# A change to a kernel

A Trainium2 kernel in raw Bass. Each change is traced through the code before it is run; then its result is given, and at the end why.

## The inputs

From the reference program:

~~~python
D_MODEL = 1024
BATCH = 1
SEQ = 1024
DEPTH = 1
HEAD_DIM = 64
SWA_Q_HEADS = 8
SWA_KV_HEADS = 2
SWA_WINDOW = 128
DIL_HEADS = 4
DIL_PAIRS = ((128, 1), (512, 4), (2048, 16))
MEM_HEADS = 4
MEM_LEN = 256
BLOCK = 128
ROPE_THETA = 10000.0
LN_EPS = 1e-5
RMS_EPS = 1e-6
DEEPNORM_ALPHA = (2 * DEPTH) ** 0.25
DEEPNORM_BETA = (8 * DEPTH) ** -0.25
W_A = SWA_Q_HEADS * HEAD_DIM
W_KV_A = SWA_KV_HEADS * HEAD_DIM
W_B = DIL_HEADS * HEAD_DIM
W_C = MEM_HEADS * HEAD_DIM
D_MIX = W_A + W_B + W_C
IN_SPLITS = (W_A, W_KV_A, W_KV_A, W_B, W_B, W_B, W_C, D_MIX)
D_IN = sum(IN_SPLITS)
kernel_name = "hymba_swa_sink_dilated_mem_deepnorm"
_drawn_inputs = setup_inputs
def setup_inputs(seed: int = 0) -> dict:
    key = jax.random.key(seed)
    ks = jax.random.split(key, 10)
    x = jax.random.normal(ks[0], (BATCH, SEQ, D_MODEL), jnp.float32)
    mem = jax.random.normal(ks[1], (BATCH, MEM_LEN, D_MODEL), jnp.float32)
    w_in = jax.random.normal(ks[2], (DEPTH, D_MODEL, D_IN), jnp.float32) * D_MODEL ** -0.5
    b_in = 0.02 * jax.random.normal(ks[3], (DEPTH, D_IN), jnp.float32)
    w_mem = jax.random.normal(ks[4], (DEPTH, D_MODEL, 2 * W_C), jnp.float32) * D_MODEL ** -0.5
    attn_sinks = 0.5 * jax.random.normal(ks[5], (DEPTH, SWA_Q_HEADS), jnp.float32)
    g_branch = 1.0 + 0.05 * jax.random.normal(ks[6], (DEPTH, D_MIX), jnp.float32)
    w_out = (jax.random.normal(ks[7], (DEPTH, D_MIX, D_MODEL), jnp.float32)
             * D_MIX ** -0.5 * DEEPNORM_BETA)
    ln_gain = 1.0 + 0.05 * jax.random.normal(ks[8], (DEPTH, D_MODEL), jnp.float32)
    ln_bias = 0.02 * jax.random.normal(ks[9], (DEPTH, D_MODEL), jnp.float32)
    return {"x": x, "mem": mem, "w_in": w_in, "b_in": b_in, "w_mem": w_mem,
            "attn_sinks": attn_sinks, "g_branch": g_branch, "w_out": w_out,
            "ln_gain": ln_gain, "ln_bias": ln_bias}
def setup_inputs(seed=0):
    import zlib
    import numpy as np
    out = dict(_drawn_inputs(seed))
    spreads = {}
    factors = {'attn_sinks': 8.0, 'g_branch': 3.866, 'ln_bias': 2.858}
    for name, (base, spread) in spreads.items():
        noise = np.random.default_rng([zlib.crc32(name.encode()), seed]).standard_normal(out[name].shape)
        drawn = base * np.exp(spread * noise) if base else spread * noise
        out[name] = __import__('jax').numpy.asarray(drawn.astype(out[name].dtype))
    for name, factor in factors.items():
        out[name] = (out[name] * factor).astype(out[name].dtype)
    return out
~~~

## The kernel

This version passes the check below. Parts that the changes do not touch are left out, as marked.

~~~python
from contextlib import ExitStack
import numpy as np
import concourse.bass as bass
from concourse import mybir
F32 = mybir.dt.float32
F32R = mybir.dt.float32r
ALU = mybir.AluOpType
ACT = mybir.ActivationFunctionType
AX = mybir.AxisListType
P = 128
SEQ = 1024
DM = 1024
MEM = 256
NB = SEQ // P
NBM = MEM // P
KT = DM // P
HD = 64
# ... lines 18 to 21 left out
PAIRS = ((128, 1), (512, 4), (2048, 16))
DEPTH = 1
ALPHA = float((2 * DEPTH) ** 0.25)
RMS_EPS = 1e-6
LN_EPS = 1e-5
SCALE = HD ** -0.5
MASKED = -1e30
# ... lines 29 to 35 stand in the diff
COL_KB, COL_VB = COL_QB + W_B, COL_QB + 2 * W_B
COL_QC = COL_VB + W_B
COL_Z = COL_QC + W_C
QKV = COL_Z
FT = (W_A + W_B + W_C) // P
GROUP = 4
TURNED = ("mk", "qc", "kb", "q")
# ... lines 43 to 46 left out
def units():
    out = []
    for i in range(NB):
# ... lines 50 to 53 left out
        if i < NB - 1:
# ... lines 55 to 58 left out
UNITS = units()
UB = len(UNITS) // NB
CLASSES, CP = 4, P // 4
# ... lines 62 to 74 left out
BRANCHES = ((0, W_A), (W_A, W_B), (W_A + W_B, W_C))
BRANCH_TILES = [list(range(lo // P, (lo + n) // P)) for lo, n in BRANCHES]
OUT_ITERATIONS = (7, 7, 7, 7, 8, 9, 5, 4)
OUT_AT = [LAST_TILE_AT + 5]
for i in range(1, NB):
    OUT_AT.append(max(OUT_AT[-1] + OUT_ITERATIONS[i - 1], UB * (i + 1) + (6 if i < NB - 1 else 1)))
def branch_done(i, j):
    return max(u for u, unit in enumerate(UNITS) if unit[0] == "abc"[j] and unit[1] == i) + 4
RMS_AT = {(i, j): max(OUT_AT[i] - 6 + j, branch_done(i, j)) for i in range(1, NB - 1) for j in range(3)}
RMS_AT.update({(0, j): OUT_AT[0] - before for j, before in enumerate((7, 4, 0))})
RMS_AT.update({(NB - 1, j): branch_done(NB - 1, j) for j in range(3)})
Y_AT = {key: v + (1 if key[0] == NB - 1 else 2) for key, v in RMS_AT.items()}
YSPLIT_AT = {key: v if key[0] == NB - 1 else v + 2 for key, v in Y_AT.items()}
BY_BRANCH = (0, NB - 1)
RES_AT = [{i: OUT_AT[i] + (n if i in BY_BRANCH else -(-n // 2)) - 1 for i, n in enumerate(OUT_ITERATIONS)},
          {i: OUT_AT[i] + n for i, n in enumerate(OUT_ITERATIONS)}]
STATS_AT = RES_AT[1]
NORM_AT = {i: v + 1 for i, v in RES_AT[1].items()}
NORM_AT[NB - 2] = YSPLIT_AT[NB - 1, 2]
# ... lines 94 to 96 left out
def halves_at(v):
    n, step = divmod(v, GATE_ITERATIONS)
    if v in (LAST_TILE_AT + 3, LAST_TILE_AT + 4):
        return [v - LAST_TILE_AT - 3 + GATES - 2]
    return [n] if step == GATE_ITERATIONS - 1 and 0 <= n < GATES - 2 else []
FAR_VALUES_AT = 6
GATE_LOAD_AT = [4 * f - 4 for f in range(FT)]
WO_LOAD_AT = [LAST_TILE_AT + part // 2 for k in range(FT) for part, made in enumerate(LAST_TILE) if (1, k) in made]
def stage_at(v, table):
    return [key for key, at in sorted(table.items()) if at == v]
def wo_tiles(v):
# ... lines 108 to 115 stand in the diff
    return NBM if of_mem else NB
def query_heads(u):
    kind, i, h0, heads, _ = UNITS[u]
    g, h = {"a": divmod(h0, GROUP), "b": (2, h0), "c": (3, h0)}[kind]
    return i, g, slice(h, h + heads)
def key_chunks(u):
# ... lines 122 to 126 left out
    return [(c, min(c + HALF, nk * P)) for c in range(0, nk * P, HALF)]
# ... lines 128 to 135 left out
def turn_tiles(u):
    kind, _, _, heads, nk = UNITS[u]
    if kind == "b":
        if far_tiles(u):
            dense = nk - far_tiles(u)
            return [HALF + (n - dense) * P for n in range(dense + len(far_groups(u)))]
# ... lines 142 to 153 left out
class Plan:
    def __init__(self):
        self.chunks = chunks()
        self.jobs = [(c, i) for c, (kind, of_mem, _, _) in enumerate(self.chunks) if c
                     for i in range(job_blocks(kind, of_mem))]
        self.last_job = {c: max(n for n, j in enumerate(self.jobs) if j[0] == c)
                         for c in range(1, len(self.chunks))}
        self.key_jobs = [n for n, (c, _) in enumerate(self.jobs) if self.chunks[c][0] == "kva"]
        self.turned = [n for n, (c, _) in enumerate(self.jobs) if self.chunks[c][0] in TURNED]
# ... lines 163 to 167 left out
        wide, narrow = [], []
        for what, n in self.steps:
            (narrow if what == "keys" else wide).append((what, n))
# ... lines 171 to 181 left out
        self.wide = {key: n for n, key in enumerate(wide)}
# ... lines 183 to 191 left out
def layer(nc, x, x_t, mem_t, w_qkv, w_gate, w_mem, b_in, sinks, g_branch, w_out, ln_gain, ln_bias,
          b_turned, ident_d, rope_d, cos_d, sin_d, mask_a_d, pick_d, sides_d, mask_b_d, q_spill, kb_spill, mk_spill,
          v_spill, out):
    plan = Plan()
    jobs, kinds = plan.jobs, plan.chunks
    n_jobs, n_units = len(jobs), len(UNITS)
    with ExitStack() as ctx:
# ... lines 199 to 206 left out
        wo_in, ln_in = [sem(f"wo_in{k}") for k in range(FT)], sem("ln_in")
# ... lines 208 to 211 left out
        res_in = [sem(f"res_in{s}") for s in range(2)]
        stored = [sem(f"stored{s}") for s in range(2)]
        wide_full, narrow_full = sem("wide_full"), sem("narrow_full")
        gate_full, x_used, out_full = sem("gate_full"), sem("x_used"), sem("out_full")
# ... lines 216 to 235 left out
        res_sum, ln_part, ln_stats = sem("res_sum"), sem("ln_part"), sem("ln_stats")
        ln_logged, ln_rstd_ready, ln_shift_ready = sem("ln_logged"), sem("ln_rstd_ready"), sem("ln_shift_ready")
        normed, gained, finished = sem("normed"), sem("gained"), sem("finished")
        centred, finished_dve = sem("centred"), sem("finished_dve")
# ... lines 240 to 277 left out
        r_s = Region(4 * nbytes(DM))
        slot = [r_z.base, r_z.base + 2 * nbytes(KT, C), r_s.base]
        w_hi = [at(f"w_hi{s}", [P, KT, C], F32R, o) for s, o in enumerate(slot)]
        w_raw = [at(f"w_raw{s}", [P, KT, C], F32, o + nbytes(KT, C)) for s, o in enumerate(slot)]
        w_lo = [at(f"w_lo{s}", [P, KT, C], F32R, o + nbytes(KT, C)) for s, o in enumerate(slot)]
        gate = [r_s.base + s * 2 * nbytes(KT, P) for s in range(2)]
        g_hi = [at(f"g_hi{s}", [P, KT, P], F32R, o) for s, o in enumerate(gate)]
        g_raw = [at(f"g_raw{s}", [P, KT, P], F32, o + nbytes(KT, P)) for s, o in enumerate(gate)]
        g_lo = [at(f"g_lo{s}", [P, KT, P], F32R, o + nbytes(KT, P)) for s, o in enumerate(gate)]
        gain = at("gain", [P, DM], F32, r_s.base)
        bias = at("bias", [P, DM], F32, r_s.base + nbytes(DM))
        res = [at(f"res{s}", [P, DM], F32, r_s.base + (2 + s) * nbytes(DM)) for s in range(2)]
# ... lines 290 to 302 left out
        r_r = Region(nbytes(NB, 2 * HD))
        rope = at("rope", [P, NB, 2 * HD], F32, r_r.base)
        r_e = Region(2 * nbytes(HALF))
        gate_e = [at(f"gate_e{s}", [P, HALF], F32, r_e.base + s * nbytes(HALF)) for s in range(2)]
        turn = at("turn", [P, 4, C], F32, r_e.base)
        r_p = Region(2 * nbytes(HALF))
        pt_at = [r_r.base, r_r.base + nbytes(HALF), r_p.base, r_p.base + nbytes(HALF)]
        prob_t = [at(f"prob_t{s}", [P, HALF], F32, o) for s, o in enumerate(pt_at)]
# ... lines 311 to 315 left out
        def small(name, *shape):
            return at(name, [P, *shape], F32, Region(-(-nbytes(*shape) // 32) * 32).base)
        turn_bias = small("turn_bias", 5, 2)
        z_bias, neg_z_bias = small("z_bias", FT), small("neg_z_bias", FT)
        g_col = small("g_col", FT)
        sink_row = small("sink_row", HA)
        lows, shifts = small("lows", HA // 2, 2, 2), small("shifts", HA // 2, 2, 2)
        mx = small("mx", 2, 2)
        nb = small("nb", 4, 2)
        gap, gap_exp = small("gap", 4, 2), small("gap_exp", 4, 2)
        den_all, rden = small("den_all", 4, 2), small("rden", 4, 2)
        sq = small("sq", 2, 3)
# ... lines 328 to 333 stand in the diff
        narrow = [ctx.enter_context(nc.psum_tensor(f"narrow{b}", [P, HALF], F32)) for b in range(2)]
        long_ps = [ctx.enter_context(nc.psum_tensor(f"long_ps{b}", [P, HALF], F32)) for b in range(2)]
        o_ps = ctx.enter_context(nc.psum_tensor("o_ps", [P, HALF], F32))
        first_ps = [long_ps[0], long_ps[1], o_ps, narrow[1]]
        def f32(ap):
            return ap.bitcast(F32)
        def bank_of(ring, turns, key):
            n = turns[key]
            return n, ring[n % len(ring)]
        def slot_of(c):
            return (c + 2) % 3
        def heads_view(ap, n):
            return ap.rearrange("p (h d) -> p h d", h=n)
        def key_dst(k):
# ... lines 348 to 365 left out
        def query_job(u):
            i, g, _ = query_heads(u)
            c = next(c for c, k in enumerate(kinds) if k[3] == g)
# ... lines 369 to 371 left out
        for u, unit in enumerate(UNITS):
# ... lines 373 to 380 left out
        def scores_turn(u):
            return plan.wide["scores", u, len(key_chunks(u)) - 1]
# ... lines 383 to 386 left out
        def _(sp):
            def load_chunk(c):
                if c == 3:
                    sp.wait_ge(first_full, 4)
                elif c > 3:
                    sp.wait_ge(wide_full, plan.wide["job", plan.last_job[c - 3]] + 1)
                _, of_mem, col, _ = kinds[c]
                src = (w_mem if of_mem else w_qkv)[col // C]
                for h in range(2):
                    k = slice(h * KT // 2, (h + 1) * KT // 2)
                    sp.dma_start(w_raw[slot_of(c)][:, k, :], src[:, k, :])\
                      .then_inc(chunk_in[slot_of(c)][h], 16)
            def load_gate(f):
                if f < 2:
                    sp.wait_ge(wide_full, plan.wide["job", plan.last_job[6]] + 1)
# ... lines 402 to 429 left out
            def store_turned(n):
# ... lines 431 to 433 left out
                for half in range(2):
# ... lines 435 to 438 left out
                    sp.dma_start(dst, f32(spill[m % 2][:, half, :, :])).then_inc(spilled[m % 2], 16)
            def load_turned_keys(n):
                c, i = jobs[n]
                sp.wait_ge(*spills(n))
                for half in range(2):
                    for piece in range(2):
# ... lines 445 to 448 left out
                        else:
                            row = piece * HD + half * HD // 2
                            dst = k_b[row:row + HD // 2, :, i * C:(i + 1) * C]
                            src = kb_spill[i, half, :, cols].rearrange("(h d) t -> d h t", d=HD // 2)
# ... lines 453 to 458 left out
            def load_far_values(c):
                sp.wait_ge(v_far_out, 16)
                of_class = v_spill.rearrange("(r c) d -> c r d", c=CLASSES)[c]
                for g, rows in enumerate((P, P // 2)):
                    sp.dma_start(v_far[0:rows, g, c, :, :].rearrange("p h d -> p (h d)"),
                                 of_class[g * P:g * P + rows]).then_inc(v_far_in, 16)
            def load_queries(u):
# ... lines 466 to 470 left out
                for twin in range(2):
                    if UNITS[u][0] == "c":
# ... lines 473 to 475 left out
                        continue
                    for half in range(2):
                        row = twin * HD + half * HD // 2
                        dst = q_pair[u % QS][row:row + HD // 2, 0:n, :]
                        src = q_spill[i, g, half].rearrange("(h d) t -> d h t", d=HD // 2)[:, heads, :]
# ... lines 481 to 503 left out
                else:
                    sp.wait_ge(gate_full, GATES)
                sp.dma_start(wo_raw[:, k, :], w_out[0, k * P:(k + 1) * P, :]).then_inc(wo_in[k], 16)
            def load_residual(i):
                if i >= 2:
                    sp.wait_ge(stored[i % 2], 16 * (i // 2))
# ... lines 510 to 521 stand in the diff
            for v in range(ITERATIONS + 3):
                if QS <= v + QS - 1 < n_units:
                    load_queries(v + QS - 1)
                if FAR_VALUES_AT <= v < FAR_VALUES_AT + CLASSES:
                    load_far_values(v - FAR_VALUES_AT)
                for f in range(2, FT):
                    if v == GATE_LOAD_AT[f]:
# ... lines 529 to 532 left out
                if v == WO_LOAD_AT[FT - 1]:
                    sp.dma_start(gain[:, :], ln_gain[0].partition_broadcast(P)).then_inc(ln_in, 16)
                    sp.dma_start(bias[:, :], ln_bias[0].partition_broadcast(P)).then_inc(ln_in, 16)
                    load_residual(0)
                    load_residual(1)
                for i in range(NB):
                    if v == NORM_AT[i] + 2:
                        store(i)
                    if v == NORM_AT[i] + 3 and i + 2 < NB:
                        load_residual(i + 2)
            sp.wait_ge(stored[0], 16 * (NB // 2))
            sp.wait_ge(stored[1], 16 * (NB // 2 + 1))
        @block.tensor
        def _(pe):
            def first_chunk():
                s = slot_of(0)
                for k in range(KT):
                    for m, (lo, _) in enumerate(FIRST_PIECES):
                        if lo == k:
                            pe.wait_ge(first_rounded, m + 1)
                            pe.wait_ge(first_split, m + 1)
                    for i in range(NB):
                        if i % (NB // 2) == 0:
                            pe.wait_ge(x_rounded, 2 * k + i // (NB // 2) + 1)
                            pe.wait_ge(x_split, 2 * k + i // (NB // 2) + 1)
                        cols = slice(i * P, (i + 1) * P)
                        dst = first_ps[i // 2][:, (i % 2) * C:(i % 2 + 1) * C]
                        pe.matmul(dst, x_hi[:, k, cols], w_hi[s][:, k, :], start=(k == 0 and i % 2 == 0),
                                  stop=False, skip_group_check=True)
                        pe.matmul(dst, x_hi[:, k, cols], w_lo[s][:, k, :], start=False, stop=False,
                                  skip_group_check=True)
                        mm = pe.matmul(dst, x_lo[:, k, cols], w_hi[s][:, k, :], start=False, stop=(k == KT - 1),
                                       skip_group_check=True)
                        if k == KT - 1 and i % 2:
                            mm.then_inc(first_full, 1)
            def project(n):
                c, i = jobs[n]
                of_mem, s = kinds[c][1], slot_of(c)
                _, bank = bank_of(wide, plan.wide, ("job", n))
# ... lines 572 to 576 left out
                if kinds[c][0] in TURNED:
                    cols = slice(i * C, (i + 1) * C)
                    for half in range(2):
                        dst, f = bank[:, half * C:(half + 1) * C], slice(half * P, (half + 1) * P)
                        for k in range(KT):
# ... lines 582 to 587 left out
                            mm = pe.matmul(dst, w_lo[s][:, k, f], t_hi[:, k, cols], start=False, stop=(k == KT - 1))
                    mm.then_inc(wide_full, 1)
                    return
                cols = slice(i * P, (i + 1) * P)
                for h in range(2):
                    pe.wait_ge(chunk_rounded, 2 * (c - 1) + h + 1)
                    pe.wait_ge(chunk_split, 4 * (c - 1) + 2 * (h + 1))
                    for k in range(h * KT // 2, (h + 1) * KT // 2):
# ... lines 596 to 598 left out
                        mm = pe.matmul(dst, t_lo[:, k, cols], w_hi[s][:, k, :], start=False, stop=(k == KT - 1))
                mm.then_inc(wide_full, 1)
# ... lines 601 to 621 left out
            def last_gate_products(part):
# ... lines 623 to 626 left out
                for h, k in LAST_TILE[part]:
# ... lines 628 to 633 left out
                    mm = pe.matmul(dst, g_lo[f % 2][:, k, :], x_hi[:, k, cols], start=False, stop=(k == KT - 1))
                    if k == KT - 1:
                        mm.then_inc(gate_full, 1)
                    elif h:
                        mm.then_inc(x_used, 1)
            def gate_products(v, part):
# ... lines 640 to 653 left out
                for k in range(share * KT // shares, (share + 1) * KT // shares):
                    pe.matmul(dst, g_hi[f % 2][:, k, :], x_hi[:, k, cols], start=(k == 0), stop=False)
                    pe.matmul(dst, g_hi[f % 2][:, k, :], x_lo[:, k, cols], start=False, stop=False)
                    mm = pe.matmul(dst, g_lo[f % 2][:, k, :], x_hi[:, k, cols], start=False, stop=(k == KT - 1))
                if share == shares - 1:
                    mm.then_inc(gate_full, 1)
            def score(u):
# ... lines 661 to 663 left out
                if u == 0:
                    pe.wait_ge(h_read, n_jobs)
                    pe.wait_ge(turned_keys_in, 64 * (MEM // C + SEQ // C))
                    last = plan.narrow["keys", len(plan.key_jobs) - 1]
                    pe.wait_ge(narrow_read[last % 2], last // 2 + 1)
                if u >= 2:
                    pe.wait_ge(probs_ready, u - 1)
                for c, (lo, hi) in enumerate(key_chunks(u)):
                    _, bank = bank_of(wide, plan.wide, ("scores", u, c))
                    for hh in range(heads):
# ... lines 674 to 677 left out
                        elif kind == "b":
                            dst, keys = bank[:, 0:hi - lo], k_b[:, h, lo:hi]
# ... lines 680 to 682 left out
                        mm = pe.matmul(dst, q[:, hh, P:2 * P], keys, start=False, stop=True)
                    mm.then_inc(wide_full, 1)
            def transpose_probs(u):
                pe.wait_ge(probs_ready, u + 1)
                tiles = turn_tiles(u)
                for c, _ in plan.pt_chunks(u):
# ... lines 689 to 691 left out
                    for j, col in enumerate(tiles[4 * c:4 * c + 4]):
                        t = pe.transpose(bank[:, j * P:(j + 1) * P], prob[u % 2][:, col:col + P], ident[:, :])
                    t.then_inc(narrow_full, 1)
            def times_v(u):
# ... lines 696 to 706 left out
                for hh in range(heads):
                    mine = [(t, col) for h, t, col in value_tiles(u) if h == hh]
                    for t, col in mine:
                        w = plan.pt[u, col // HALF] % 4
                        at_col = hh * VW
                        mm = pe.matmul(o_ps[:, at_col:at_col + VW],
                                       prob_t[w][:, col % HALF:col % HALF + P], v_tile(u, t, hh),
                                       start=(t == mine[0][0]), stop=(t == mine[-1][0] and not groups))
                for g, (_, n) in enumerate(groups):
                    w, h = plan.pt[u, 0] % 4, UNITS[u][2]
                    at_col = (UNITS[u][4] - far_tiles(u) + g) * P
                    for c in range(CLASSES):
                        rows = slice(c * CP, (c + 1) * CP)
                        mm = pe.matmul(o_ps[rows, 0:VW], prob_t[w][0:n * CP, at_col + c * CP:at_col + (c + 1) * CP],
                                       v_far[0:n * CP, g, c, h, :], start=False, stop=(g == len(groups) - 1),
                                       tile_position=(0, c * CP))
                mm.then_inc(pv_done, 1)
            def transpose_y(i, j):
                pe.wait_ge(o_scaled, 3 * i + j + 1)
                n, bank = bank_of(narrow, plan.narrow, ("y", i, j))
                pe.wait_ge(narrow_read[n % 2], n // 2)
                for c, f in enumerate(BRANCH_TILES[j]):
                    t = pe.transpose(bank[:, c * P:(c + 1) * P], qo[:, i % QO, f * P:(f + 1) * P], ident[:, :])
                t.then_inc(narrow_full, 1)
            def out_products(i, v, part):
                order = out_order(i)
# ... lines 733 to 741 stand in the diff
                    if p == 0 and i == 0 and half == 0:
                        pe.wait_ge(wo_split, k + 1)
                    if p == 0 and k == 0 and i == 0:
                        pe.wait_ge(gate_done, GATES - 1 + half)
                    if p == 0 and k == 0 and i > 0:
# ... lines 747 to 755 stand in the diff
                    gate_products(v, part)
                for i in range(NB):
                    if OUT_AT[i] <= v < OUT_AT[i] + OUT_ITERATIONS[i]:
                        out_products(i, v, part)
            filler(0, 0)
            for v in range(ITERATIONS):
# ... lines 762 to 773 left out
        def _(act):
            for m, (lo, hi) in enumerate(FIRST_PIECES):
                act.dma_start(w_raw[slot_of(0)][:, lo:hi, :], w_qkv[COL_VB // C, :, lo:hi, :])\
                   .then_inc(first_in[m], 16)
            nc.scalar.preload_act_table_set("natural_log_exp_and_others")
            def chunk_hi(c):
                s = slot_of(c)
                for h in range(2):
                    act.wait_ge(chunk_in[s][h], 16 * (c // 3 + 1 if c % 3 else c // 3))
                    k = slice(h * KT // 2, (h + 1) * KT // 2)
                    act.activation(w_hi[s][:, k, :], w_raw[s][:, k, :], ACT.Copy).then_inc(chunk_rounded, 1)
            def first_hi(m):
                s = slot_of(0)
                k = slice(*FIRST_PIECES[m])
                act.wait_ge(first_in[m], 16)
                act.activation(w_hi[s][:, k, :], w_raw[s][:, k, :], ACT.Copy).then_inc(first_rounded, 1)
            def x_hi_half(k, h):
                cols = slice(h * HALF, (h + 1) * HALF)
                act.wait_ge(x_in[k][h], 16)
                act.activation(x_hi[:, k, cols], x_raw[:, k, cols], ACT.Copy).then_inc(x_rounded, 1)
            def memory_hi():
                act.wait_ge(mem_in, 16)
                for h in range(2):
                    k = slice(h * KT // 2, (h + 1) * KT // 2)
# ... lines 798 to 844 left out
            def half_sigmoid(n):
# ... lines 846 to 852 left out
                act.activation(e, e, ACT.Ln, bias=1.0).then_inc(gate_logged, 1)
                act.wait_ge(gate_logged, n + 1)
                act.activation(e, e, ACT.Exp, scale=-1.0).then_inc(gate_sigmoid, 1)
            def unit_exp(u):
# ... lines 857 to 868 left out
                for hh in range(heads):
                    cols = slice(hh * P, (hh + 1) * P) if kind == "a" else slice(hh * C, hh * C + nk * P)
                    if far_tiles(u):
                        cols = slice(HALF - (nk - far_tiles(u)) * P, HALF + far_tiles(u) * CP)
# ... lines 873 to 876 left out
                    e = act.activation(prob[s][:, cols], src, ACT.Exp, bias=shift)
# ... lines 878 to 891 left out
            def branch_rms(i, j):
                lo, n = BRANCHES[j]
                act.wait_ge(o_done, branch_done(i, j) - 3)
                act.activation(square_out[:, 0:n], qo[:, i % QO, lo:lo + n], ACT.Square, scale=float(n) ** -0.5,
                               accum_out=sq[:, i % 2, j:j + 1]).then_inc(squares, 1)
                act.wait_ge(squares, 3 * i + j + 1)
                act.activation(rms_log[:, i % 2, j:j + 1], sq[:, i % 2, j:j + 1], ACT.Ln, bias=RMS_EPS)\
# ... lines 899 to 903 left out
                act.activation(qo[:, i % QO, lo:lo + n], qo[:, i % QO, lo:lo + n], ACT.Copy,
# ... lines 905 to 908 left out
            for v in range(ITERATIONS):
# ... lines 910 to 915 left out
                if 0 <= v - 1 < n_units:
                    unit_exp(v - 1)
                f, since = divmod(v, 2 * GATE_ITERATIONS)
                if since == GATE_ITERATIONS and 1 <= f < FT - 1:
                    gate_hi(f + 1)
                for n in halves_at(v):
# ... lines 922 to 930 stand in the diff
                for i, j in stage_at(v, YSPLIT_AT):
                    n = plan.narrow["y", i, j]
                    act.wait_ge(narrow_read[n % 2], n // 2 + 1)
                    f = slice(BRANCH_TILES[j][0], BRANCH_TILES[j][-1] + 1)
                    act.activation(y_hi[:, i % QO, f, :], zt[:, f, i * P:(i + 1) * P], ACT.Copy).then_inc(y_rounded, 1)
                for i in stage_at(v, STATS_AT):
                    s = i % 2
                    act.wait_ge(ln_stats, i + 1)
                    act.activation(ln_log[:, s:s + 1], moments[:, s, 1:2], ACT.Ln, bias=LN_EPS).then_inc(ln_logged, 1)
                    act.wait_ge(ln_logged, i + 1)
                    act.activation(ln_rstd[:, s:s + 1], ln_log[:, s:s + 1], ACT.Exp, scale=-0.5)\
                       .then_inc(ln_rstd_ready, 1)
        @block.vector
        def _(dve):
            def first_lo(m):
                s = slot_of(0)
                k = slice(*FIRST_PIECES[m])
                dve.wait_ge(first_rounded, m + 1)
                dve.tensor_tensor(w_lo[s][:, k, :], w_raw[s][:, k, :], f32(w_hi[s][:, k, :]), ALU.subtract)\
                   .then_inc(first_split, 1)
            def x_lo_half(k, h):
                cols = slice(h * HALF, (h + 1) * HALF)
                dve.wait_ge(x_rounded, 2 * k + h + 1)
                dve.tensor_tensor(x_lo[:, k, cols], x_raw[:, k, cols], f32(x_hi[:, k, cols]), ALU.subtract)\
                   .then_inc(x_split, 1)
            def chunk_lo(c, q):
                s, k = slot_of(c), slice(q * KT // 4, (q + 1) * KT // 4)
                dve.wait_ge(chunk_rounded, 2 * (c - 1) + q // 2 + 1)
                dve.tensor_tensor(w_lo[s][:, k, :], w_raw[s][:, k, :], f32(w_hi[s][:, k, :]), ALU.subtract)\
                   .then_inc(chunk_split, 1)
            def memory_lo(q):
                k = slice(q * KT // 4, (q + 1) * KT // 4)
                dve.wait_ge(mem_rounded, q // 2 + 1)
                dve.tensor_tensor(mem_lo[:, k, :], mem_raw[:, k, :], f32(mem_hi[:, k, :]), ALU.subtract)\
                   .then_inc(mem_split, 1)
            def first_gate_lo(f, q):
                k = slice(q * KT // 2, (q + 1) * KT // 2)
                dve.wait_ge(gate_rounded, f + 1)
                dve.tensor_tensor(g_lo[f][:, k, :], g_raw[f][:, k, :], f32(g_hi[f][:, k, :]), ALU.subtract)\
                   .then_inc(first_gates_split, 1)
            def finish_first():
                b = heads_view(b_row[:, C:2 * C], HB).unsqueeze(1).to_broadcast([P, 2, HB, HD])
                dve.wait_ge(bias_in, 32)
                for j in range(4):
                    dve.wait_ge(first_full, j + 1)
                    dve.tensor_tensor(v_b[:, 2 * j:2 * j + 2, :, 0:HD],
                                      first_ps[j][:, :].rearrange("p (i h d) -> p i h d", i=2, h=HB),
                                      b, ALU.add).then_inc(first_read, 1)
            def keys_lo(k):
# ... lines 980 to 982 left out
                dve.tensor_tensor(dst[HD:P], bank[HD:P, 0:heads * P].rearrange("p (h t) -> p h t", h=heads),
                                  f32(dst[HD:P]), ALU.subtract).then_inc(narrow_read[n % 2], 1)
            def finish_job(n):
                c, i = jobs[n]
                kind = kinds[c][0]
                dve.wait_ge(wide_full, plan.wide["job", n] + 1)
# ... lines 989 to 995 left out
            def finish_turned(n, bank):
# ... lines 997 to 1030 left out
                dve.tensor_tensor(turn[:, 1, :], turn[:, 1, :], turn[:, 3, :], ALU.add).then_inc(turn_rotated, 1)
            def turned_lo(n):
# ... lines 1033 to 1042 left out
                else:
                    dve.scalar_tensor_tensor(split[:, 1], turn[:, 0:2, :].rearrange("p a (b t) -> p a b t", b=2), SCALE,
                                             f32(split[:, 0]), ALU.mult, ALU.subtract).then_inc(turn_split, 1)
            def finish_keys(n, bank):
# ... lines 1047 to 1055 left out
                dve.tensor_tensor(h_sb[:, :], bank[:, 0:W_KV], b[:, 0:W_KV], ALU.add).then_inc(h_read, 1)
# ... lines 1057 to 1062 left out
                half = HD // 2
# ... lines 1064 to 1069 left out
                dve.tensor_tensor(keys2[k % 2][:, :, :, :], r3.unsqueeze(2).to_broadcast(shape),
                                  s3.unsqueeze(2).to_broadcast(shape), ALU.add).then_inc(keys_rotated, 1)
# ... lines 1072 to 1096 left out
            dve.tensor_scalar(neg_z_bias[:, :], z_bias[:, :], -1.0, None, ALU.mult).then_inc(negated, 1)
            pairs = sink_row[:, :].rearrange("p (j h) -> p j h", h=2)
            dve.tensor_scalar(lows[:, :, :, 1], pairs, -1.0, None, ALU.mult).then_inc(negated, 1)
            dve.tensor_copy(shifts[:, :, :, 1], pairs).then_inc(negated, 1)
            def half_silu(n):
                f, h = divmod(n, 2)
                dve.wait_ge(gate_sigmoid, n + 1)
                dve.scalar_tensor_tensor(zt[:, f, h * HALF:(h + 1) * HALF], long_ps[n % 2][:, :], z_bias[:, f:f + 1],
                                         gate_e[n % 2][:, :], ALU.add, ALU.mult).then_inc(gate_done, 1)
            def sink_max(u):
# ... lines 1107 to 1109 left out
                dve.tensor_reduce(gap[:, r, :], shifts[:, j, :, :], AX.X, ALU.add).then_inc(sink_gap_ready, 1)
# ... lines 1111 to 1121 left out
            def unit_max(u):
# ... lines 1123 to 1126 left out
                if kind == "c":
                    dve.wait_ge(wide_full, plan.wide["scores", u, 0] + 1)
# ... lines 1129 to 1132 left out
                if two_tiles(u):
                    dve.wait_ge(wide_full, plan.wide["scores", u, 0] + 1)
# ... lines 1135 to 1150 left out
                for c, (lo, hi) in enumerate(key_chunks(u)):
                    dve.wait_ge(wide_full, plan.wide["scores", u, c] + 1)
# ... lines 1153 to 1161 left out
                    else:
                        for hh in range(heads):
                            ttr = dve.tensor_tensor_reduce(prob[s][:, hh * P:(hh + 1) * P],
                                                           bank[:, hh * C:hh * C + P], mask_a[:, :], 1.0, -3e38,
                                                           ALU.add, ALU.max, mx[:, s, hh:hh + 1])
                ttr.then_inc(row_max, 1)
                dve.wait_ge(row_max, masked_index[u] + 1)
                if kind == "b":
# ... lines 1170 to 1172 left out
                    for g, (first, n) in enumerate(far_groups(u)):
                        if g:
                            dve.wait_ge(far_merged, done + g)
                        at_col = HALF if g == 0 else 0
                        dve.tensor_reduce(prob[s][:, HALF + g * P:HALF + g * P + n * CP],
                                          prob[s][:, at_col:at_col + n * P].rearrange("p (j c) -> p j c", c=CLASSES),
# ... lines 1179 to 1184 left out
            def unit_out(u):
                kind, i, _, heads, _ = UNITS[u]
                r = u % 4
                if i >= QO and u == i * UB:
                    dve.wait_ge(out_full, 2 * (i - QO) + 2)
# ... lines 1190 to 1192 left out
                if kind == "a":
                    dve.wait_ge(sink_exp_ready, a_index[u] + 1)
                    dve.tensor_tensor(den_all[:, r, :], total, gap_exp[:, r, :], ALU.add).then_inc(den_sum, 1)
# ... lines 1196 to 1200 left out
                dve.tensor_tensor(heads_view(qo[:, i % QO, col:col + heads * HD], heads), o_u[:, :, 0:HD],
                                  rden[:, r, 0:heads].unsqueeze(2).to_broadcast([P, heads, HD]), ALU.mult)\
# ... lines 1203 to 1205 left out
            for v in range(ITERATIONS):
# ... lines 1207 to 1214 left out
                for i, j in stage_at(v, Y_AT):
                    n, bank = bank_of(narrow, plan.narrow, ("y", i, j))
                    dve.wait_ge(narrow_full, n + 1)
                    tiles = len(BRANCH_TILES[j])
                    z = zt[:, BRANCH_TILES[j][0]:BRANCH_TILES[j][-1] + 1, i * P:(i + 1) * P]
                    y = bank[:, 0:tiles * P].rearrange("p (f t) -> p f t", f=tiles)
                    if j == 1:
                        z = z.rearrange("p f (m c) -> p f m c", c=CLASSES)
                        y = y.rearrange("p f (c m) -> p f m c", c=CLASSES)
# ... lines 1224 to 1242 stand in the diff
                        dve.scalar_tensor_tensor(res[i % 2][:, cols], res[i % 2][:, cols], ALPHA, long_ps[half][:, :],
                                                 ALU.mult, ALU.add).then_inc(res_sum, 1)
                        dve.wait_ge(res_sum, 2 * i + half + 1)
                        dve.bn_stats(stats[:, i % 2, half, :], res[i % 2][:, cols]).then_inc(ln_part, 1)
                for k in wo_tiles(v):
                    dve.wait_ge(wo_rounded, k + 1)
# ... lines 1249 to 1256 stand in the diff
                pool.wait_ge(gate_rounded, f + 1)
                pool.tensor_tensor(g_lo[f % 2][:, :, :], g_raw[f % 2][:, :, :], f32(g_hi[f % 2][:, :, :]),
                                   ALU.subtract).then_inc(gate_split, 1)
            for v in (v_a, v_b, v_c):
                pool.memset(v[:, :, :, HD:VW], 1.0).then_inc(ones_set, 1)
            for v in range(ITERATIONS):
                for i, j in stage_at(v, YSPLIT_AT):
                    pool.wait_ge(y_rounded, 3 * i + j + 1)
                    f, cols = slice(BRANCH_TILES[j][0], BRANCH_TILES[j][-1] + 1), slice(i * P, (i + 1) * P)
                    pool.tensor_tensor(y_lo[:, f, cols], zt[:, f, cols], f32(y_hi[:, i % QO, f, :]), ALU.subtract)\
# ... lines 1267 to 1279 stand in the diff
def rope_table():
    pos = np.arange(SEQ, dtype=np.float32)
    inv = np.float32(10000.0) ** (-np.arange(0, HD, 2, dtype=np.float32) / np.float32(HD))
    ang = pos[:, None] * inv[None, :].astype(np.float32)
    c, s = np.cos(ang), np.sin(ang)
    return np.concatenate([c, c, -s, s], axis=1).astype(np.float32)
def turned_tables():
    table = rope_table()
    return [np.ascontiguousarray(np.tile(table[:, lo:lo + HD // 2].T, (GROUP, 1))) for lo in (0, HD + HD // 2)]
# ... lines 1289 to 1291 left out
def masks():
# ... lines 1293 to 1297 left out
    d = rows + (NB - 1) * P - np.arange(SEQ)[None, :]
# ... lines 1299 to 1301 left out
def by_chunk(w, width):
    n = w.shape[1] // width
    return np.ascontiguousarray(w.reshape(KT, P, n, width).transpose(2, 1, 0, 3))
def kernel(**inputs):
# ... lines 1306 to 1313 left out
    for cols in (slice(COL_QA, COL_QA + W_A), slice(COL_QB, COL_QB + W_B), slice(COL_KB, COL_KB + W_B)):
# ... lines 1315 to 1328 left out
    out = nc.dram_tensor("out", (1, SEQ, DM), F32, kind="ExternalOutput").ap()
    q_spill = nc.dram_tensor("q_spill", (NB, 4, 2, P, 2 * P), F32, kind="Internal").ap()
# ... lines 1331 to 1336 left out
~~~

## The check

Each version is built for the chip and then run in the instruction-level simulator with its race detector on. The run must end, and the outputs must be finite and agree with the reference within bounds. A version can fail by a data race, a semaphore race, a deadlock, NaN or inf, wrong values, a read of memory that it has not written, or a refusal by the build. The simulator fills memory that was never written with NaN and refuses most reads of bytes that still belong to an earlier tile.

## Change 1, to the kernel above

~~~diff
--- before.py
+++ after.py
@@ -29,7 +29,6 @@
 C = 256
 HALF = 512
 VW = HD + 2
-POOL_COLS = 320
 W_A, W_KV, W_B, W_C = HA * HD, GA * HD, HB * HD, HC * HD
 COL_QA, COL_KA, COL_VA = 0, W_A, W_A + W_KV
 COL_QB = COL_VA + W_KV
@@ -108,8 +107,12 @@
     return [k for k in range(FT) if WO_AT[k] == v]
 def out_order(i):
     halves_of = [[0, 1]] if i in BY_BRANCH else [[0], [1]]
-    return [(half, k, p) for halves in halves_of for tiles in BRANCH_TILES
-            for half in halves for k in tiles for p in range(3)]
+    order = [(half * HALF, HALF, k, p) for halves in halves_of for tiles in BRANCH_TILES
+             for half in halves for k in tiles for p in range(3)]
+    if i < NB - 1:
+        return order
+    kept = [o for o in order if o[2] not in BRANCH_TILES[-1]]
+    return kept + [(lo, C, k, p) for lo in range(0, DM, C) for k in BRANCH_TILES[-1] for p in range(3)]
 def job_blocks(kind, of_mem):
     if kind in TURNED:
         return MEM // C if of_mem else SEQ // C
@@ -328,6 +331,7 @@
         rms_log, rms = small("rms_log", 2, 3), small("rms", 2, 3)
         square_out = at("square_out", [P, W_A], mybir.dt.bfloat16, Region(2 * W_A).base)
         stats, moments = small("stats", 2, 2, 6), small("moments", 2, 2)
+        last_stats = small("last_stats", DM // C, 6)
         ln_log, ln_rstd, ln_shift = small("ln_log", 2), small("ln_rstd", 2), small("ln_shift", 2)
         assert top <= nc.sbuf_usable_end, top
         wide = [ctx.enter_context(nc.psum_tensor(f"wide{b}", [P, HALF], F32)) for b in range(3)]
@@ -510,12 +514,10 @@
                 sp.dma_start(res[i % 2][:, :], x[0, i * P:(i + 1) * P, :]).then_inc(res_in[i % 2], 16)
             def store(i):
                 if i == NB - 1:
-                    sp.wait_ge(finished_dve, 1)
-                    sp.dma_start(out[0, i * P:(i + 1) * P, POOL_COLS:], res[i % 2][:, POOL_COLS:])\
-                      .then_inc(stored[i % 2], 16)
-                    sp.wait_ge(finished, i + 1)
-                    sp.dma_start(out[0, i * P:(i + 1) * P, 0:POOL_COLS], res[i % 2][:, 0:POOL_COLS])\
-                      .then_inc(stored[i % 2], 16)
+                    for h in range(2):
+                        sp.wait_ge(finished_dve, h + 1)
+                        sp.dma_start(out[0, i * P:(i + 1) * P, h * HALF:(h + 1) * HALF],
+                                     res[i % 2][:, h * HALF:(h + 1) * HALF]).then_inc(stored[i % 2], 16)
                     return
                 sp.wait_ge(finished, i + 1)
                 sp.dma_start(out[0, i * P:(i + 1) * P, :], res[i % 2][:, :]).then_inc(stored[i % 2], 16)
@@ -733,9 +735,11 @@
                 quarters = 4 * OUT_ITERATIONS[i]
                 first = 4 * (v - OUT_AT[i]) + part
                 end = 4 * (v - OUT_AT[i]) + (1, 4)[part]
-                half_done = {half: max(n for n, o in enumerate(order) if o[0] == half) for half in range(2)}
+                last = order[-1][1]
+                part_done = [max(n for n, o in enumerate(order) if o[0] <= lo < o[0] + o[1]) for lo in range(0, DM, last)]
                 for n in range(first * len(order) // quarters, end * len(order) // quarters):
-                    half, k, p = order[n]
+                    lo, width, k, p = order[n]
+                    half, at_col = divmod(lo, HALF)
                     j = max(b for b in range(3) if BRANCH_TILES[b][0] <= k)
                     if p == 0 and k == BRANCH_TILES[j][0]:
                         pe.wait_ge(y_split, 3 * i + j + 1)
@@ -747,9 +751,9 @@
                         pe.wait_ge(res_sum, 2 * i + half - 1)
                     y = y_lo[:, k, i * P:(i + 1) * P] if p == 2 else y_hi[:, i % QO, k, :]
                     w = wo_lo if p == 1 else wo_hi
-                    mm = pe.matmul(long_ps[half][:, :], y, w[:, k, half * HALF:(half + 1) * HALF],
-                                   start=(k == 0 and p == 0), stop=(n == half_done[half]))
-                    if n == half_done[half]:
+                    mm = pe.matmul(long_ps[half][:, at_col:at_col + width], y, w[:, k, lo:lo + width],
+                                   start=(k == 0 and p == 0), stop=(n in part_done), skip_group_check=(last < HALF))
+                    if n in part_done:
                         mm.then_inc(out_full, 1)
             def filler(v, part):
                 if v < LAST_TILE_AT + len(LAST_TILE) // 2:
@@ -922,9 +926,10 @@
                     half_sigmoid(n)
                 for i in stage_at(v, NORM_AT):
                     s = i % 2
-                    cols = slice(0, DM if i < NB - 1 else POOL_COLS)
+                    if i == NB - 1:
+                        continue
                     act.wait_ge(ln_shift_ready, i + 1)
-                    act.activation(res[s][:, cols], res[s][:, cols], ACT.Identity, bias=ln_shift[:, s:s + 1],
+                    act.activation(res[s][:, :], res[s][:, :], ACT.Identity, bias=ln_shift[:, s:s + 1],
                                    scale=ln_rstd[:, s:s + 1]).then_inc(normed, 1)
                 for i, j in stage_at(v, RMS_AT):
                     branch_rms(i, j)
@@ -1224,19 +1229,15 @@
                     dve.tensor_tensor(z, y, z, ALU.mult).then_inc(narrow_read[n % 2], 1)
                 for i in stage_at(v, NORM_AT):
                     s = i % 2
+                    if i == NB - 1:
+                        continue
                     dve.wait_ge(ln_rstd_ready, i + 1)
                     dve.scalar_tensor_tensor(ln_shift[:, s:s + 1], moments[:, s, 0:1], -1.0, ln_rstd[:, s:s + 1],
                                              ALU.mult, ALU.mult).then_inc(ln_shift_ready, 1)
-                    if i == NB - 1:
-                        cols = slice(POOL_COLS, DM)
-                        dve.wait_ge(ln_in, 32)
-                        dve.scalar_tensor_tensor(res[s][:, cols], res[s][:, cols], moments[:, s, 0:1], gain[:, cols],
-                                                 ALU.subtract, ALU.mult).then_inc(centred, 1)
-                        dve.wait_ge(centred, 1)
-                        dve.scalar_tensor_tensor(res[s][:, cols], res[s][:, cols], ln_rstd[:, s:s + 1], bias[:, cols],
-                                                 ALU.mult, ALU.add).then_inc(finished_dve, 1)
                 for half in range(2):
                     for i in stage_at(v, RES_AT[half]):
+                        if i == NB - 1:
+                            continue
                         cols = slice(half * HALF, (half + 1) * HALF)
                         dve.wait_ge(res_in[i % 2], 16 * (i // 2 + 1))
                         dve.wait_ge(out_full, 2 * i + half + 1)
@@ -1249,8 +1250,34 @@
                     dve.scalar_tensor_tensor(wo_lo[:, k, :], wo_raw[:, k, :], g_col[:, k:k + 1], f32(wo_hi[:, k, :]),
                                              ALU.mult, ALU.subtract).then_inc(wo_split, 1)
                 for i in stage_at(v, STATS_AT):
-                    dve.wait_ge(ln_part, 2 * i + 2)
-                    dve.bn_aggr(moments[:, i % 2, :], stats[:, i % 2, :, :]).then_inc(ln_stats, 1)
+                    if i < NB - 1:
+                        dve.wait_ge(ln_part, 2 * i + 2)
+                        dve.bn_aggr(moments[:, i % 2, :], stats[:, i % 2, :, :]).then_inc(ln_stats, 1)
+            def last_norm():
+                i, s = NB - 1, (NB - 1) % 2
+                dve.wait_ge(res_in[s], 16 * (i // 2 + 1))
+                for q in range(DM // C):
+                    cols, bank_cols = slice(q * C, (q + 1) * C), slice(q * C % HALF, q * C % HALF + C)
+                    dve.wait_ge(out_full, 2 * i + q + 1)
+                    dve.scalar_tensor_tensor(res[s][:, cols], res[s][:, cols], ALPHA, long_ps[q * C // HALF][:, bank_cols],
+                                             ALU.mult, ALU.add).then_inc(res_sum, 1)
+                    dve.wait_ge(res_sum, 2 * i + q + 1)
+                    dve.bn_stats(last_stats[:, q, :], res[s][:, cols]).then_inc(ln_part, 1)
+                dve.wait_ge(ln_part, 2 * i + DM // C)
+                dve.bn_aggr(moments[:, s, :], last_stats[:, :, :]).then_inc(ln_stats, 1)
+                dve.wait_ge(ln_stats, i + 1)
+                dve.wait_ge(ln_in, 32)
+                for h in range(2):
+                    cols = slice(h * HALF, (h + 1) * HALF)
+                    dve.scalar_tensor_tensor(res[s][:, cols], res[s][:, cols], moments[:, s, 0:1], gain[:, cols],
+                                             ALU.subtract, ALU.mult).then_inc(centred, 1)
+                dve.wait_ge(ln_rstd_ready, i + 1)
+                for h in range(2):
+                    cols = slice(h * HALF, (h + 1) * HALF)
+                    dve.wait_ge(centred, h + 1)
+                    dve.scalar_tensor_tensor(res[s][:, cols], res[s][:, cols], ln_rstd[:, s:s + 1], bias[:, cols],
+                                             ALU.mult, ALU.add).then_inc(finished_dve, 1)
+            last_norm()
         @block.gpsimd
         def _(pool):
             def gate_lo(f):
@@ -1267,13 +1294,14 @@
                         .then_inc(y_split, 1)
                 for i in stage_at(v, NORM_AT):
                     s = i % 2
-                    cols = slice(0, DM if i < NB - 1 else POOL_COLS)
+                    if i == NB - 1:
+                        continue
                     if i == 0:
                         pool.wait_ge(ln_in, 32)
                     pool.wait_ge(normed, i + 1)
-                    pool.tensor_tensor(res[s][:, cols], res[s][:, cols], gain[:, cols], ALU.mult).then_inc(gained, 1)
+                    pool.tensor_tensor(res[s][:, :], res[s][:, :], gain[:, :], ALU.mult).then_inc(gained, 1)
                     pool.wait_ge(gained, i + 1)
-                    pool.tensor_tensor(res[s][:, cols], res[s][:, cols], bias[:, cols], ALU.add).then_inc(finished, 1)
+                    pool.tensor_tensor(res[s][:, :], res[s][:, :], bias[:, :], ALU.add).then_inc(finished, 1)
                 f, since = divmod(v, 2 * GATE_ITERATIONS)
                 if since == GATE_ITERATIONS and 1 <= f < FT - 1:
                     gate_lo(f + 1)
~~~

### Trace

1. The hunks, in order.
 - Constants: `POOL_COLS` is removed.
 - `out_order`: entries become (lo, width, k, p), and block 7 ends in 256-column quarters.
 - Small buffers: `last_stats` [P, 4, 6] is added.
 - SP `store`: block 7 goes out as two halves on `finished_dve` 1 and 2.
 - PE `out_products`: uses `part_done`, writes column slices of `long_ps[0..1]`, and increments `out_full` per part.
 - ACT: `NORM_AT` work is skipped for block 7.
 - DVE: the `NORM_AT`, `RES_AT` and `STATS_AT` work for block 7 moves to `last_norm()`, after the loop. It touches `res[1]`, `long_ps`, `moments`, `res_sum`, `ln_part`, `ln_stats`, `centred` and `finished_dve`.
 - Pool: gain and bias work is skipped for block 7.

2. `out_order(7)`. `BRANCH_TILES` is [0..3], [4,5], [6,7], and `BY_BRANCH` holds 7, so the base order has 48 entries. `o[2]` is k, so `kept` drops 12 and leaves 36. The tail adds 4 * 2 * 3 = 24, for 60 in all. Each column receives 18 products from `kept` and 6 from the tail, which is 8 tiles times 3 terms. The arithmetic is complete.

3. `part_done`. For block 7 `last` is 256. For lo = 0 the last covering entry is 41; for 256 it is 47, for 512 it is 53, for 768 it is 59. For i < 7 `last` is 512 and the two entries are the old half ends. The loop bounds use `quarters` = 16, so the last slice ends at 16 * 60 // 16 = 60. Nothing is dropped.

4. Accumulation flags. `start=(k == 0 and p == 0)` occurs once per bank in block 7, with width 512. The tail has k of 6 or 7, so start is false. The Trainium skill's PSUM page says a matmul without `first_mm` adds where the bit is set, and that `last_mm` changes nothing. The stop at n = 41 therefore does not disturb columns 256:512, and `skip_group_check` is true for the block. The values are right.

5. `out_full` counts. Blocks 0 to 6 give 14, and block 7 gives 15, 16, 17, 18. `last_norm` waits for 14 + q + 1, which is 15 to 18. `unit_out` waits `2 * (i - QO) + 2`, below these. The counts agree and only PE is shown to increment.

6. Does that wait order the read of the bank against PE? At q = 0 DVE waits for 15, set by n = 41, and reads `long_ps[0][:, 0:256]`. PE then runs n = 42 to 47, which write `long_ps[0][:, 256:512]`. At v = OUT_AT[7] + 2, part 1 covers n = 33 to 44, so n = 41 and n = 42 are in one loop. The waits visible there are for `p == 0 and k == BRANCH_TILES[j][0]` on `y_split` (already reached at n = 36), for i == 0, and for k == 0. None of them makes n = 42 wait for DVE's read.

7. The same at q = 2. n = 53 gives `out_full` 17, and DVE reads `long_ps[1][:, 0:256]`. n = 54 to 59 follow in the slice 48 to 60 and write `long_ps[1][:, 256:512]` on all 128 partitions. DVE's `res_sum` increments for block 7 have no waiter on PE: the PE wait `2 * i + half - 1` needs k == 0 and asks only for 13 or 14. Each `long_ps` tensor is [P, 512] fp32, 2 KiB, one bank. The accesses share bank and quadrants though their columns are disjoint.

8. The PSUM page states that a TensorE write and a VectorE read on one bank and quadrant at once raise `PSUM_COLLISION` even at disjoint columns, and that guarding must be by bank, not by address. Before the change each wait was for a whole half, thus for the last write into the bank. Now DVE's read and PE's next quarter are unordered. DVE may arrive late at q = 0, but no semaphore makes it late.

9. Remaining DVE chain. `res_sum` reaches 15 to 18 with matching waits. `ln_part` has 14 from earlier blocks, then 18, and the wait is `2 * i + DM // C` = 18. `bn_aggr` reads all of `last_stats`, and each of its four rows is written by a `bn_stats` before that wait. `ln_stats` becomes 8, which ACT awaits at STATS_AT[7] and DVE itself awaits.

10. Deadlock? ACT's block 7 statistics wait for a DVE instruction now placed after the DVE loop. STATS_AT[7] is OUT_AT[7] + 4, after the last products, and the stats are the last item of an ACT iteration. The later NORM_AT[7] work is skipped on ACT, DVE and Pool. No shown DVE loop step after this point needs later ACT work. ACT then gives `ln_rstd_ready` 8, which DVE awaits. No cycle appears.

11. `res[1]`: SP's load is awaited by `res_in[1]` at 64. `centred` reaches 2 with waits for 1 and 2, and `finished_dve` reaches 2 with SP waits for 1 and 2. `stored[1]` receives three stores plus two, giving 80 = 16 * (8 // 2 + 1). Pool's `finished` stops at 7, and `store(7)` no longer awaits it. These close.

12. `moments[:, 1]` and `ln_rstd[:, 1]`: block 5's ACT read of `moments` precedes `ln_rstd_ready` 6, which DVE awaited. Block 5's DVE read of `ln_rstd` precedes `ln_shift_ready` 6, which ACT awaited. `gain` and `bias` are covered by `ln_in` at 32. `last_stats` adds 96 bytes, a small growth. Operands are fp32, at most one tensor from PSUM per instruction, all legal.

13. Weighing. Values, counts and progress all close. What stays open is the same-bank access of steps 6 and 7: DVE reads the first quarter of a bank with PE's writes to the second quarter of that bank unordered, twice. The forecast is a PSUM bank conflict, counted as a data race. The remaining doubt is whether the two engines are found overlapping, or whether the detector compares only bytes, which are disjoint.

Verdict before the run: it fails with a data race (chance of passing: 36 in 100).

### Result

The version failed with a data race.

~~~text
PsumBankConflict: PSUM bank conflict (core 0): DVE READ(long_ps0) and the earlier PE WRITE(long_ps0) both use PSUM bank 5, partitions 0-31, and nothing orders them: the earlier instruction is PE instruction #3140 and engine DVE is only synchronized with PE instructions through #3134.
Prior Instruction I-4825 :  PE Matmult out=[dt.float32@long_ps0_set+256:[[512, 128], [1, 256]]] in=[dt.float32r@wo_hi_52_set+7424:[[8192, 128], [1, 256]], dt.float32r@y_lo_70_set+8064:[[8192, 128], [1, 128]]] start_tensor_calc=False stop_tensor_calc=True tile_size=(128, 128) tile_position=(0, 0)  update:S[out_full]++1
Current Instruction I-7751 : DVE TensorScalarPtr wait:S[out_full]>=15 out=[dt.float32@res1_89_set:[[1024, 128], [1, 256]]] in=[dt.float32@res1_89_set:[[1024, 128], [1, 256]], 1.189207115002721, dt.float32@long_ps0_set:[[512, 128], [1, 256]]] op0=AluOpType.mult reverse0=False op1=AluOpType.add reverse1=False apply_transpose=False is_tensor_scalar_addr=False is_scalar_tensor_tensor=True is_tensor_tensor_scan=False negate_second_output=False  update:S[res_sum]++1
~~~

## Trying a fix

Steps 6 to 8 found it: PE #3134 fits n = 41, counted by `out_full` >= 15, and #3140 fits n = 47, writing `long_ps0` columns 256:512. The wait in `last_norm` must cover each bank's last write: 16 for q 0 and 1, 18 for q 2 and 3.

~~~diff
--- before.py
+++ after.py
@@ -1259,5 +1259,5 @@
                 for q in range(DM // C):
                     cols, bank_cols = slice(q * C, (q + 1) * C), slice(q * C % HALF, q * C % HALF + C)
-                    dve.wait_ge(out_full, 2 * i + q + 1)
+                    dve.wait_ge(out_full, 2 * i + 2 * (q // 2) + 2)
                     dve.scalar_tensor_tensor(res[s][:, cols], res[s][:, cols], ALPHA, long_ps[q * C // HALF][:, bank_cols],
                                              ALU.mult, ALU.add).then_inc(res_sum, 1)
~~~

Counts 16 and 18 are posted by n = 47 and n = 59, the last writes into the two banks, so both reads follow every write there. Bank 0 is read while PE writes only bank 1. No count changes, and PE waits for no increment of `last_norm`, so no cycle appears. The residual risk is a fault hidden behind the first, likely in the moved statistics or left-out lines; steps 9 to 12 found those closed. Chance of passing: 88 in 100.

The patched version passed the check.

The run confirms that the wait for 16 or 18 orders each DVE read behind the last PE write into its bank, in the simulator; the patched version was not run on a chip. Steps 9 to 12 could close only the printed lines, not the left-out ones; for those the passing run is the only support. The patch cures the fault in `long_ps[0]` and, by the same line, the like pair in `long_ps[1]`. It gives up the overlap of the q = 0 and q = 2 reads with PE's next quarter, but keeps the quarters themselves and the DVE-only ending.

## Why change 1 failed

The rule comes from the message and from the PSUM page of the Trainium skill: accesses by two engines to one bank and quadrant must be ordered, whatever columns they touch. The old kernel was protected because its half-wide `out_full` wait followed the last write into the bank. A chip is exposed too: the page measured `PSUM_COLLISION` and wrong reads for such pairs at disjoint columns when the accesses overlap in time. No chip run is shown.

The trace in hindsight. The forecast was right. Steps 6 and 7 decided it, and step 8 supplied the bank rule. The result settles step 13's doubt: for two engines in PSUM, as here, the detector compares banks and partitions, and disjoint bytes do not clear the pair. The second pair, in `long_ps[1]`, was not reported in the failing run, which stopped at the first; the patched version orders that pair as well. Step 10 rests partly on left-out loop lines; the patched version keeps `last_norm()` and the skips for block 7 and runs to its end, which supports no deadlock in simulation.

To carry over. When a change signals parts of a PSUM result before the bank's last matmul, check that every later write to that bank and quadrant is ordered with the read: either the reader waits for the write, or the write waits for the read. Disjoint columns give no protection; separate banks or separate quadrants do.
